# A change to a kernel

A Trainium2 kernel in Tile. Each change is traced through the code before it is run; then its result is given, and at the end why.

## The inputs

From the reference program:

~~~python
D_MODEL = 1024
BATCH = 1
SEQ = 256
DEPTH = 1
MEM_LEN = 256
SSM_WIDTH = 512
SSM_GROUP = 16
SSM_GROUPS = SSM_WIDTH // SSM_GROUP
SSM_STATE = 64
DSA_HEADS = 8
DSA_HEAD_DIM = 64
IDX_HEADS = 4
IDX_DIM = 64
IDX_TOPK_MAX = 256
Q_BLOCK = 128
MEM_HEADS = 4
MEM_HEAD_DIM = 128
N_BRANCHES = 3
ROPE_THETA = 10000.0
N_GROUPS = 4
EXPERTS_PER_GROUP = 8
N_EXPERTS = N_GROUPS * EXPERTS_PER_GROUP
TOP_K_EXPERTS = 2
EXPERT_FF = 512
EPS = 1e-6
IN_SPLITS = (SSM_WIDTH, DSA_HEADS * DSA_HEAD_DIM, DSA_HEAD_DIM, DSA_HEAD_DIM, IDX_HEADS * IDX_DIM, IDX_DIM, IDX_HEADS, MEM_HEADS * MEM_HEAD_DIM, N_BRANCHES * D_MODEL)
IN_COLS = sum(IN_SPLITS)
kernel_name = 'hybrid_s5_dsa_memxattn_hmoe'
F32 = jnp.float32
~~~

The reference program's inputs, by name, type and shape:

~~~text
x: float32 [1, 256, 1024]
mem: float32 [1, 256, 1024]
positions: int32 [1, 256]
g_mix: float32 [1, 1024]
g_mem: float32 [1, 1024]
w_in: float32 [1, 1024, 5060]
lam_re: float32 [1, 32, 64]
lam_im: float32 [1, 32, 64]
log_dt: float32 [1, 32]
b_re: float32 [1, 32, 64, 16]
b_im: float32 [1, 32, 64, 16]
c_re: float32 [1, 32, 16, 64]
c_im: float32 [1, 32, 16, 64]
d_skip: float32 [1, 512]
w_glu: float32 [1, 512, 512]
g_q: float32 [1, 64]
g_k: float32 [1, 64]
g_qm: float32 [1, 128]
g_km: float32 [1, 128]
w_mem_kv: float32 [1, 1024, 1024]
w_up_ssm: float32 [1, 512, 1024]
w_up_dsa: float32 [1, 512, 1024]
w_up_mem: float32 [1, 512, 1024]
w_out: float32 [1, 1024, 1024]
g_ffn: float32 [1, 1024]
w_group: float32 [1, 1024, 4]
b_group: float32 [1, 4]
w_expert: float32 [1, 1024, 32]
b_expert: float32 [1, 4, 8]
w_gate: float32 [1, 32, 1024, 512]
w_up: float32 [1, 32, 1024, 512]
w_down: float32 [1, 32, 512, 1024]
~~~

## The kernel

This version passes the check below. Parts that the changes do not touch are left out, as marked.

~~~python
from contextlib import ExitStack
import numpy as np
import concourse.bass as bass
import concourse.tile as tile
from concourse import mybir
from concourse._compat import with_exitstack
F32 = mybir.dt.float32
F32R = mybir.dt.float32r
BF16 = mybir.dt.bfloat16
I32 = mybir.dt.int32
I16 = mybir.dt.int16
U16 = mybir.dt.uint16
AF = mybir.ActivationFunctionType
ALU = mybir.AluOpType
AX = mybir.AxisListType
PSUM = bass.MemoryType.PSUM
D = 1024
T = 256
EPS = 1e-6
NE = 32
FF = 512
CAP = 32
# ... lines 23 to 26 left out
CW2 = float((np.array([TWO_PI - CW1], np.float32).view(np.uint32) & np.uint32(0xFFFFF000)).view(np.float32)[0])
CW3 = TWO_PI - CW1 - CW2
NEG = -3.0e38
MARK = -3.4e38
# ... lines 31 to 36 stand in the diff
def _offsets(widths):
    off, o = {}, 0
    for k, w in widths.items():
# ... lines 40 to 51 stand in the diff
    dbg = dbg or {}
    V, G, S, PE, SP = nc.vector, nc.gpsimd, nc.scalar, nc.tensor, nc.sync
    def dump(name, ap):
        if name in dbg:
            SP.dma_start(dbg[name], ap)
    def dump_sum(name, hi, lo):
        if name in dbg:
            t = sl(23, 0, 1024, b=4, t=T)
            V.tensor_tensor(t, hi, lo, ALU.add)
            SP.dma_start(dbg[name], t)
    pool = ctx.enter_context(tc.tile_pool(name="pool", bufs=1))
    arena = pool.tile([128, len(FIXED), SLOT], F32, name="arena")
    cur = {}
    def new(s, dt=F32):
# ... lines 66 to 71 stand in the diff
        n = int(np.prod(shape))
        v = misc[:, used[0]:used[0] + n]
        used[0] += n
        assert used[0] <= MISC, used[0]
        return v if len(shape) == 1 else v.rearrange("p (a b) -> p a b", a=shape[0])
    def sl(s, off, n, /, **dims):
        v = (cur[s] if s in GEN else arena[:, FIXED.index(s)])[:, off:off + n]
        if dims:
            names = list(dims)
            v = v.rearrange("p (" + " ".join(names) + ") -> p " + " ".join(names), **{k: dims[k] for k in names[:-1]})
        return v
    def ec(k):
        return early[:, E_OFF[k][0]:E_OFF[k][1]]
    ident, iota, halfpi = ec("ident"), ec("iota"), ec("halfpi")
# ... lines 86 to 93 left out
    def at():
        return AT.tile([128, 512], F32, tag="at", name="at")
    x_tok = sl(0, 0, 2048, t=2, d=D)
    for s_ in (1, 2, 3, 4):
        new(s_, F32R)
    for s_ in (5, 6, 13, 18, 24):
        new(s_)
    hT = [sl(s, 0, 2048, k=8, t=T) for s in (1, 2)]
    mT = [sl(s, 0, 2048, k=8, t=T) for s in (3, 4)]
    xT_raw, mT_raw = sl(5, 0, 2048, k=8, t=T), sl(6, 0, 2048, k=8, t=T)
    RAW, SPL = (7, 8, 9), (10, 11, 12)
# ... lines 105 to 111 left out
    def pair_of(n):
        if n not in made:
            new(places[n], F32R)
            made[n] = [sl(places[n], 1024 * i, 1024, k=4, t=T) for i in range(2)]
        return made[n]
    toks = [sl(*at_, 1024, t=2, c=512) for at_ in ((0, 0), (0, 1024), (13, 1024))]
    qT, qiT = sl(14, 0, 1024, k=4, t=T), sl(14, 1024, 512, k=2, t=T)
    kbd = sl(14, 1536, 512)
    a_tok, kibd, sneg = sl(15, 0, 904, t=2, c=452), sl(15, 904, 512), sl(15, 1416, 512, t=2, s=T)
    kmT, qmT = sl(16, 0, 1024, k=4, t=T), sl(16, 1024, 1024, k=4, t=T)
    vm, uT = sl(17, 0, 1024, t=2, c=512), sl(17, 1024, 1024, k=4, t=T)
    lC, lAB = sl(18, 0, 1024).rearrange("p (g k h) -> p g k h", g=16, k=2), \
        sl(18, 1024, 1024).rearrange("p (q w s) -> p q w s", q=4, w=2)
    mem_tok = sl(22, 0, 2048, t=2, d=D)
    sms = [sl(22, 1024 * i, 1024, h=4, s=T) for i in range(2)]
# ... lines 127 to 134 stand in the diff
    def job(name, lhs, srcs, w, evac):
        j = dict(name=name, lhs=lhs, srcs=srcs, w=w, evac=evac, kts=4 * len(srcs), w2={}, ps=None, done=False)
        jobs.append(j)
        for i in range(2 * len(srcs)):
            if i % 2 == 0:
                halves_q.append((j, i // 2))
            quarters.append((j, i, len(halves_q) - 1))
        return j
    nload = [0]
    def load_half(n):
# ... lines 145 to 151 stand in the diff
            return
        j, i, hc = quarters[q]
        load_half(hc)
        w = j["w"]
        src = sl(RAW[hc % 3], 2 * w * (i % 2), 2 * w)
        new(SPL[q % 3], F32R)
# ... lines 158 to 164 stand in the diff
        j, i, _ = quarters[q]
        if j["ps"] is None:
            j["ps"] = [pj() for _ in range(2)]
# ... lines 168 to 176 stand in the diff
                PE.matmul(ps, lhsT=lh, rhs=lo[:, k], start=False, stop=False)
                PE.matmul(ps, lhsT=ll, rhs=hi[:, k], start=False, stop=kt == j["kts"] - 1)
        if 2 * i + 2 == j["kts"]:
# ... lines 180 to 182 left out
            j["done"] = True
    rx, rm, rxh = mi(2), mi(2), mi(2)
    def scaled(dst, r):
# ... lines 186 to 188 left out
    def gated(n, nh):
        def ev(tt, ps):
            S.activation(gate(n)[:, tt, 512 * nh:512 * nh + 512], ps, AF.Tanh, scale=rxh[:, tt:tt + 1])
        return ev
    def halves(ap):
        return [ap[:, 0:4, :], ap[:, 4:8, :]]
# ... lines 195 to 197 left out
    def merge(n, nh, first):
        def ev(tt, ps):
            gt = gate(n)[:, tt, 512 * nh:512 * nh + 512]
            m = mg[:, tt, 512 * nh:512 * nh + 512]
            if first:
                V.scalar_tensor_tensor(m, gt, 1.0, ps, ALU.add, ALU.mult)
            else:
                V.scalar_tensor_tensor(gt, gt, 1.0, ps, ALU.add, ALU.mult)
                (V if n == "s" else G).tensor_tensor(m, m, gt, ALU.add)
        return ev
    def glu_ev(tt, ps):
        S.activation(tg[:, tt, :], ps, AF.Tanh, scale=0.5)
    def out_ev(nh):
        def ev(tt, ps):
            xs = x_tok[:, tt, 512 * nh:512 * nh + 512]
            V.scalar_tensor_tensor(xs, ps, 0.5, xs, ALU.mult, ALU.add)
        return ev
    Ju = job("u", hT, halves(A["w_u"]), 512, scaled(toks[0], rx))
    Ja = job("a", hT, halves(A["w_a"]), 452, scaled(a_tok, rx))
    Jq = job("q", hT, halves(A["w_q"]), 512, scaled(toks[1], rx))
# ... lines 218 to 245 stand in the diff
    def sumsq(dst, src):
        for tt in range(2):
            S.activation(junk, src[:, tt, :], AF.Square, accum_out=dst[:, tt:tt + 1])
    def inv_sqrt(v, n):
# ... lines 250 to 258 stand in the diff
    def reduce_angle(a, k):
        V.tensor_scalar(k, a, 1.0 / TWO_PI, MAGIC, ALU.mult, ALU.add)
        V.tensor_scalar(k, k, MAGIC, None, ALU.subtract)
        for c in (CW1, CW2, CW3):
            V.scalar_tensor_tensor(a, k, -c, a, ALU.mult, ALU.add)
        V.tensor_scalar(a, a, PI_LO, -PI_LO, ALU.min, ALU.max)
    turn, rdec = mi(16), mi(16)
    def ssm_params():
        sc = [sl(23, 520 + 16 * i, 16) for i in range(12)]
        lre, lim = ec("lre"), ec("lim")
        dt, are, th, thk, sth, cth, ar, ai, nn, t1, cr, ci = sc
# ... lines 270 to 276 left out
        S.activation(cth, thk, AF.Sin, scale=-1.0, bias=halfpi)
# ... lines 278 to 296 left out
        t2 = sl(21, 1024, 256, g=16, h=16)
# ... lines 298 to 314 left out
    for n_, nm in enumerate("qki"):
        rope_t[nm] = [sl(23, 768 + 256 * n_ + 128 * i, 128, t=2, c=64) for i in range(2)]
    def positions():
        V.tensor_copy(pc_f, posc)
        def parts(src, n, o):
            r = src.bitcast(U16).rearrange("p (n two) -> p n two", two=2)
            s = src.bitcast(I16).rearrange("p (n two) -> p n two", two=2)
            lo, hi = sl(13, o, n), sl(13, o + n, n)
# ... lines 323 to 327 left out
        for tt in range(2):
# ... lines 329 to 336 left out
        for tt in range(2):
            V.tensor_scalar_mul(ang[:, tt, :], ec("inv"), pc_f[:, tt:tt + 1])
# ... lines 339 to 341 left out
        S.activation(cos_t, angk, AF.Sin, scale=-1.0, bias=halfpi)
# ... lines 343 to 367 left out
    def head_rms(src, nh, dh, sq, slot, gb=None):
# ... lines 369 to 376 left out
    def cols(tt):
        return slice(tt * 128, tt * 128 + 128)
    def transposed(src, n):
        ps = tp()
# ... lines 381 to 386 left out
    def tables(hb):
# ... lines 388 to 393 left out
        G.tensor_scalar(k, k, 1.0, -MAGIC, ALU.mult, ALU.add)
        G.tensor_tensor(m, m, k, ALU.subtract)
        S.activation(b["st"], m, AF.Sin, scale=6.283185)
        S.activation(b["ct"], m, AF.Abs)
        S.activation(b["ct"], b["ct"], AF.Sin, scale=-6.283185, bias=halfpi)
    def ssm():
        yield from ssm_params()
        tables(0)
# ... lines 402 to 409 stand in the diff
            blk, rp = hb // 2, hb % 2
            if rp == 0:
                ps = tp()
                for w in range(2):
# ... lines 414 to 422 stand in the diff
                    PE.matmul(ps[:, 256 * j:256 * j + 256], lhsT=lAB[:, 2 * rp + j, w, :], rhs=uT[:, blk, :],
                              start=True, stop=True)
            RE, IM = (p.rearrange("p (j t) -> p j t", j=2) for p in (RE, IM))
# ... lines 426 to 455 left out
                V.scalar_tensor_tensor(uT[:, blk, :], uT[:, blk, :], ec("dskip")[:, blk:blk + 1], yps[:, 0:T],
                                       ALU.mult, ALU.add)
# ... lines 458 to 460 left out
        hi, lo = pair_of("ysp")
# ... lines 462 to 465 left out
        for tt in range(2):
# ... lines 467 to 469 left out
            hi, lo = (v[:, :, cols(tt)] for v in pair_of("ys"))
# ... lines 471 to 474 left out
    mx, ssum = mi(16), mi(16)
# ... lines 476 to 485 left out
    def p_transposed(sm, PT):
        for kt in range(2):
            ps = tp()
            for j in range(4):
                PE.transpose(ps[:, 128 * j:128 * j + 128], sm[:, j, kt * 128:kt * 128 + 128], ident)
            S.copy(PT[:, kt], ps.rearrange("p (b t) -> p b t", b=4))
    def y_split(n, h, c, ps):
        hi, lo = (v[:, h, c] for v in pair_of("y" + n))
        S.copy(hi, ps)
# ... lines 495 to 504 stand in the diff
        for tt in range(2):
            c = cols(tt)
            qk = sl(22, 512 * tt, 512, h=8, d=64)
            tmp = sl(22, 1024, 512)
            rope(qk[:, 0:5, :], a_tok[:, tt, 128:448].rearrange("p (h d) -> p h d", h=5), rope_t["i"], tt, 5, tmp)
            G.tensor_copy(qk[:, 5, :], qk[:, 4, :])
# ... lines 511 to 524 left out
        for tt in range(2):
# ... lines 526 to 541 left out
        for tt in range(2):
# ... lines 543 to 550 left out
        dump("sneg", sneg)
        yield Jq
        for tt in range(2):
            src = toks[1][:, tt, :].rearrange("p (h d) -> p h d", h=8)
            head_rms(src, 8, 64, sl(22, 512 * tt, 512), tt)
            yield 1.5
            qr = sl(22, 512 * tt, 512, h=8, d=64)
# ... lines 558 to 565 stand in the diff
            for h4 in range(2):
                sm, PT = sms[h4], PTs[h4]
                m = mx[:, 8 + 4 * h4:12 + 4 * h4]
                for i in range(2):
                    ps = at()
                    PE.matmul(ps, lhsT=qT[:, 2 * h4 + i, cols(tt)], rhs=kbd, start=True, stop=True)
                    for o in range(2):
                        V.tensor_tensor_reduce(sm[:, 2 * i + o, :], ps[:, 256 * o:256 * o + 256], sneg[:, tt, :], 1.0,
# ... lines 574 to 580 left out
                for i in range(2):
                    for o in range(2):
                        for kt in range(2):
                            PE.matmul(ps[64 * o:64 * o + 64, i, :], lhsT=v_tok[:, kt, :], rhs=PT[:, kt, 2 * i + o, :],
                                      start=kt == 0, stop=kt == 1)
                y_split("d", slice(2 * h4, 2 * h4 + 2), cols(tt), ps)
                yield 0.4
        dump_sum("ydT", *pair_of("yd"))
        for J, tok, dst, g in ((Jkm, toks[0], kmT, "gkm"), (Jqm, toks[2], qmT, "gqm")):
            yield J
            for tt in range(2):
# ... lines 592 to 602 stand in the diff
                    PE.matmul(ps[:, 256 * i:256 * i + 256], lhsT=qmT[:, 2 * h2 + i, cols(tt)], rhs=kmT[:, 2 * h2 + i, :],
                              start=True, stop=True)
                pv = ps.rearrange("p (h s) -> p h s", h=2)
                V.tensor_reduce(m[:, 2 * h2:2 * h2 + 2], pv, AX.X, ALU.max)
                S.copy(sm[:, 2 * h2:2 * h2 + 2, :], pv)
# ... lines 608 to 623 stand in the diff
                new(s_, F32R)
                mgT.append(sl(s_, 0, 2048, k=8, t=T))
        for tt in range(2):
            ps = transposed(mg[:, tt, 512 * nh:512 * nh + 512], 4).rearrange("p (b t) -> p b t", b=4)
# ... lines 628 to 634 stand in the diff
            if not ready:
                return
            g = min(ready, key=lambda g: g[1])
            try:
                r = next(g[0])
            except StopIteration:
                gens.remove(g)
                continue
            if isinstance(r, dict):
                g[2] = r
            else:
                g[1] += r
                g[2] = None
                budget -= r
    def drain(gen_done):
        while any(g[0] is gen_done for g in gens):
            n = len(gens)
# ... lines 652 to 663 stand in the diff
        s = RING[n % len(RING)]
        new(s)
        chunk_at[n] = sl(s, 0, SLOT)
        return chunk_at[n]
    def feed(upto):
        while fed[0] < min(upto, len(allc)):
            c = allc[fed[0]]
# ... lines 671 to 680 stand in the diff
            g = next((g for g in gens if g[0] is gen), None)
            if g is None or (g[2] is not None and not g[2]["done"]):
                return
            try:
                r = next(gen)
            except StopIteration:
                gens.remove(g)
                return
            g[2] = r if isinstance(r, dict) else None
    x2T_ = []
    def x2_T(nh):
        if not x2T_:
            new(24)
            x2T_.append(sl(24, 0, 2048, k=8, t=T))
        x2T = x2T_[0]
# ... lines 696 to 812 stand in the diff
    PE.matmul(pps[:, 1, :], lhsT=lc("tri"), rhs=asg_f[:, 1, :], start=False, stop=True)
# ... lines 814 to 820 stand in the diff
    cmax, nro = mi(1)[0:1], mi(1)[0:1].bitcast(I32)
    V.tensor_reduce(cmax, cps, AX.X, ALU.max)
    V.tensor_scalar(cmax, cmax, 1.0 / CAP, -0.5 / CAP - 0.5, ALU.mult, ALU.add)
    V.tensor_scalar(cmax, cmax, MAGIC, None, ALU.add)
# ... lines 825 to 864 stand in the diff
                    PE.matmul(gu[32 * q:32 * q + 32, :], lhsT=xe[:, kt, 32 * j:32 * j + 32],
                              rhs=w[:, kt % 4, 256 * (q % 2):256 * (q % 2) + 256], start=kt == 0, stop=kt == 7,
# ... lines 867 to 919 stand in the diff
    def rows8(m):
        return np.ascontiguousarray(m.reshape(128, 8, -1))
    def tiles(m):
        return np.ascontiguousarray(m.reshape(-1, 128, m.shape[1]).transpose(1, 0, 2))
    def rep(v):
        return np.broadcast_to(v.reshape(1, -1), (128, v.size))
    def pairs(m):
        m = m.reshape(16, 2, *m.shape[1:])
        return np.moveaxis(m, 0, 2).reshape(128, 16, *m.shape[3:])
# ... lines 929 to 942 stand in the diff
    }
    cr, ci = (i[n][0].transpose(0, 2, 1) for n in ("c_re", "c_im"))
    bc = [pairs(m).reshape(128, -1) for m in (i["b_re"][0], i["b_im"][0], cr, ci)]
# ... lines 946 to 951 stand in the diff
        "w_qm": rows8(w[:, 1476:1988]),
        "w_g": np.stack([rows8(w[:, 1988 + 512 * j:1988 + 512 * j + 512]) for j in range(6)]),
        "w_km": rows8(i["w_mem_kv"][0][:, :512]), "w_vm": rows8(i["w_mem_kv"][0][:, 512:]),
        "w_glu": tiles(i["w_glu"][0]),
# ... lines 956 to 962 stand in the diff
def kernel(**inputs):
    import concourse.bacc as bacc
    from concourse.bass_utils import run_bass_kernel_spmd
    arrays = layout(**inputs)
    nc = bacc.Bacc("TRN2", target_bir_lowering=False, num_devices=1)
# ... lines 968 to 974 stand in the diff
~~~

## The check

Each version is built for the chip and then run in the instruction-level simulator with its race detector on. The run must end, and the outputs must be finite and agree with the reference within bounds. A version can fail by a data race, a semaphore race, a deadlock, NaN or inf, wrong values, a read of memory that it has not written, or a refusal by the build. The simulator fills memory that was never written with NaN and refuses most reads of bytes that still belong to an earlier tile. Tile gives a tile its slot at its first write; tiles of one tag take their slots in the order in which the code first writes them, while other ready work may be reordered; a deadlock over slots is found when the kernel is built.

## Change 1, to the kernel above

~~~diff
--- before.py
+++ after.py
@@ -31,6 +31,7 @@
 THR = -3.35e38
 MS = 128.0 ** -0.5
 SLOT = 2048
+PAR = dict(b=[3.4], pm=4, a0=0.0, s0=0.0, m0=5.0, warm=12)
 NSLOT = 25
 GEN = (1, 2, 3, 4, 5, 6, 10, 11, 12, 13, 18, 24)
 FIXED = [s for s in range(NSLOT) if s not in GEN]
@@ -40,12 +41,12 @@
         off[k] = (o, o + w)
         o += w
     return off, o
-_EARLY = dict(gmix=8, gmem=8, halfpi=1, mask4=4, dskip=4, lre=16, lim=16, ldt=16, inv=32, iota=256, ident=128, gq=64,
+_EARLY = dict(halfpi=1, mask4=4, dskip=4, lre=16, lim=16, ldt=16, inv=32, iota=256, ident=128, gq=64,
               gk=64, gqm=128, gkm=128)
-_LATE = dict(gffn=8, bias=36, wr=288, tri=128, ones=128)
+_LATE = dict(gffn=8, gff=8, bias=36, wr=288, tri=128, ones=128)
 E_OFF, E_END = _offsets(_EARLY)
 L_OFF, L_END = _offsets(_LATE)
-MISC = 7 * 256 - E_END
+MISC = 7 * 256 - E_END - 16
 @with_exitstack
 def hybrid_kernel(ctx: ExitStack, tc: tile.TileContext, A: dict, out: bass.AP, dbg=None):
     nc = tc.nc
@@ -66,6 +67,7 @@
         if s in GEN:
             cur[s] = pool.tile([128, SLOT], dt, tag=f"s{s}", name=f"s{s}")
     early = pool.tile([128, E_END], F32, name="early")
+    g8 = pool.tile([128, 2, 8], F32, name="g8")
     misc = pool.tile([128, MISC], F32, name="misc")
     used = [0]
     def mi(*shape):
@@ -127,8 +129,13 @@
     PTs = [sl(23, 1024 * i, 1024).rearrange("p (k h q) -> p k h q", k=2, h=4) for i in range(2)]
     caus, cneg = sl(24, 0, 512, t=2, s=T), sl(24, 512, 512, t=2, s=T)
     Zp = [sl(24, 1024 + 512 * i, 512).rearrange("p (g r h) -> p g r h", g=16, r=2) for i in range(2)]
-    SP.dma_start(early, A["early"])
+    SP.dma_start(g8, A["g8"])
     SP.dma_start(xT_raw[:, 0:4], A["xT"][:, 0:4])
+    warm = sl(24, 0, 512).bitcast(BF16)
+    G.memset(warm, 0.0)
+    wps = at()
+    for _ in range(PAR["warm"]):
+        PE.matmul(wps, lhsT=warm[:, 0:128], rhs=warm[:, 0:512], start=True, stop=True)
     jobs = []
     quarters = []
     halves_q = []
@@ -145,7 +152,11 @@
         while nload[0] <= n and nload[0] < len(halves_q):
             j, i = halves_q[nload[0]]
             dst = sl(RAW[nload[0] % 3], 0, 4 * j["w"], k=4, w=j["w"])
-            SP.dma_start(dst, j["srcs"][i])
+            if nload[0] == 0:
+                for k in range(0, 4, 2):
+                    SP.dma_start(dst[:, k:k + 2], j["srcs"][i][:, k:k + 2])
+            else:
+                SP.dma_start(dst, j["srcs"][i])
             nload[0] += 1
     def split(q):
         if q >= len(quarters):
@@ -158,7 +169,7 @@
         hi, lo = (sl(SPL[q % 3], 1024 * n, 2 * w) for n in range(2))
         j["w2"][i] = [v.rearrange("p (k w) -> p k w", k=2) for v in (hi, lo)]
         S.copy(hi, src)
-        (G if q % 4 == 3 else V).tensor_tensor(lo, src, hi, ALU.subtract)
+        (G if q % PAR['pm'] == PAR['pm'] - 1 else V).tensor_tensor(lo, src, hi, ALU.subtract)
         if i % 2 == 1:
             load_half(hc + 3)
     def product(q):
@@ -168,9 +179,10 @@
         w = j["w"]
         hi, lo = j["w2"][i]
         lhs = j["lhs"]() if callable(j["lhs"]) else j["lhs"]
-        for k in range(2):
-            kt = 2 * i + k
-            for tt in range(2):
+        last = 2 * i + 2 == j["kts"]
+        for k, tt in [(k, tt) for tt in range(2) for k in range(2)] if last else \
+                [(k, tt) for k in range(2) for tt in range(2)]:
+                kt = 2 * i + k
                 ps = j["ps"][tt][:, :w]
                 lh, ll = (lhs[n][:, kt, tt * 128:tt * 128 + 128] for n in range(2))
                 PE.matmul(ps, lhsT=lh, rhs=hi[:, k], start=kt == 0, stop=False)
@@ -218,28 +230,32 @@
     Jkm = job("km", mT, halves(A["w_km"]), 512, scaled(toks[0], rm))
     Jvm = job("vm", mT, halves(A["w_vm"]), 512, scaled(vm, rm))
     Jqm = job("qm", hT, halves(A["w_qm"]), 512, scaled(toks[2], rx))
-    for n, b in (("d", 1), ("m", 2), ("s", 0)):
-        for nh in range(2):
-            Jgate = job("g" + n, hT, halves(A["w_g"][2 * b + nh]), 512, gated(n, nh))
-    Jd = [job("d", lambda: pair_of("yd"), [A["w_upb"][1, nh]], 512, merge("d", nh, True)) for nh in range(2)]
+    def gates(n, b):
+        return [job("g" + n, hT, halves(A["w_g"][2 * b + nh]), 512, gated(n, nh)) for nh in range(2)]
+    def ups(n, b):
+        return [job(n, lambda: pair_of("y" + n), [A["w_upb"][b, nh]], 512, merge(n, nh, n == "d")) for nh in range(2)]
+    Jgd, Jgm = gates("d", 1), gates("m", 2)
+    Jd, Jm = ups("d", 1), ups("m", 2)
+    Jgs = gates("s", 0)
     Jglu = job("glu", lambda: pair_of("ysp"), [A["w_glu"]], 512, glu_ev)
-    Jm = [job("m", lambda: pair_of("ym"), [A["w_upb"][2, nh]], 512, merge("m", nh, False)) for nh in range(2)]
-    Js = [job("s", lambda: pair_of("ys"), [A["w_upb"][0, nh]], 512, merge("s", nh, False)) for nh in range(2)]
+    Js = ups("s", 0)
     Jo = [job("o", mgT, halves(A["w_o"][nh]), 512, out_ev(nh)) for nh in range(2)]
     load_half(0)
     SP.dma_start(xT_raw[:, 4:8], A["xT"][:, 4:8])
     load_half(1)
+    SP.dma_start(early, A["early"])
     SP.dma_start(x_tok, A["x"].rearrange("(t p) d -> p t d", p=128))
+    posr, posc = sl(23, 256, 256).bitcast(I32), sl(23, 512, 2).bitcast(I32)
+    SP.dma_start(sl(21, 0, 1024), A["ssm_bc"])
     load_half(2)
-    posr, posc = sl(23, 256, 256).bitcast(I32), sl(23, 512, 2).bitcast(I32)
     SP.dma_start(posr, A["pos_row"])
     SP.dma_start(posc, A["pos_col"])
     bre, bim, cre, cim = (sl(21, 256 * i, 256, g=16, h=16) for i in range(4))
-    SP.dma_start(sl(21, 0, 1024), A["ssm_bc"])
     SP.dma_start(mT_raw, A["memT"])
     SP.dma_start(mem_tok, A["mem"].rearrange("(t p) d -> p t d", p=128))
     def split_T(dst, raw, g):
         for k in range(8):
+            yield 0.4
             S.activation(dst[0][:, k], raw[:, k], AF.Copy, scale=g[:, k:k + 1])
             V.scalar_tensor_tensor(dst[1][:, k], raw[:, k], g[:, k:k + 1], dst[0][:, k], ALU.mult, ALU.subtract)
     junk = sl(23, 1536, 512).bitcast(BF16)
@@ -250,9 +266,9 @@
         V.tensor_scalar(v, v, 1.0 / n, EPS, ALU.mult, ALU.add)
         S.activation(v, v, AF.Sqrt)
         V.reciprocal(v, v)
-    split_T(hT, xT_raw, ec("gmix"))
-    split(0)
-    split(1)
+    for n_, _ in enumerate(split_T(hT, xT_raw, g8[:, 0])):
+        if n_ in (1, 3):
+            split(n_ // 2)
     sumsq(rx, x_tok)
     inv_sqrt(rx, D)
     V.tensor_scalar_mul(rxh, rx, 0.5)
@@ -402,8 +418,8 @@
         yield Ju
         for tt in range(2):
             ps = transposed(toks[0][:, tt, :], 4)
-            V.tensor_copy(uT[:, :, cols(tt)], ps.rearrange("p (b t) -> p b t", b=4))
-        yield 1.3
+            S.copy(uT[:, :, cols(tt)], ps.rearrange("p (b t) -> p b t", b=4))
+        yield 0.1
         yps = None
         for hb in range(8):
             b = hbuf[hb % 2]
@@ -414,9 +430,9 @@
                     PE.transpose(ps[:, 128 * w:128 * w + 128], Zp[w].rearrange("p g r h -> p (g r h)")[
                         :, 128 * blk:128 * blk + 128], ident)
                 for q in range(4):
-                    V.tensor_scalar_mul(lAB[:, q].rearrange("p w s -> p (w s)"), ps[:, 0:256],
-                                        ec("mask4")[:, q:q + 1])
-                yield 1.4
+                    S.activation(lAB[:, q].rearrange("p w s -> p (w s)"), ps[:, 0:256], AF.Copy,
+                                 scale=ec("mask4")[:, q:q + 1])
+                yield 0.1
             RE, IM = at(), at()
             for w, ps in ((0, RE), (1, IM)):
                 for j in range(2):
@@ -495,10 +511,6 @@
         V.tensor_tensor(lo, ps, hi, ALU.subtract)
     def attention():
         yield from positions()
-        split_T(mT, mT_raw, ec("gmem"))
-        sumsq(rm, mem_tok)
-        inv_sqrt(rm, D)
-        yield 3.0
         G.memset(kbd, 0.0)
         G.memset(kibd, 0.0)
         yield Ja
@@ -558,8 +570,8 @@
             rope(qr, src, rope_t["q"], tt, 8, sl(22, 1024 + 512 * tt, 512))
             yield 1.9
             ps = transposed(sl(22, 512 * tt, 512), 4)
-            V.tensor_copy(qT[:, :, cols(tt)], ps.rearrange("p (b t) -> p b t", b=4))
-            yield 0.6
+            S.copy(qT[:, :, cols(tt)], ps.rearrange("p (b t) -> p b t", b=4))
+            yield 0.1
         dump("qT", qT)
         v_tok = a_tok[:, :, 64:128]
         for tt in range(2):
@@ -592,11 +604,12 @@
                 head_rms(tok[:, tt, :].rearrange("p (h d) -> p h d", h=4), 4, 128, sl(22, 512 * tt, 512), tt, ec(g))
                 yield 1.4
                 ps = transposed(tok[:, tt, :], 4)
-                V.tensor_copy(dst[:, :, cols(tt)], ps.rearrange("p (b t) -> p b t", b=4))
-                yield 0.6
+                S.copy(dst[:, :, cols(tt)], ps.rearrange("p (b t) -> p b t", b=4))
+                yield 0.1
         yield Jvm
-        for tt in range(2):
-            sm, PT, m = sms[tt], PTs[tt], mx[:, 8 + 4 * tt:12 + 4 * tt]
+        PT = sl(23, 0, 2048).rearrange("p (k h q) -> p k h q", k=2, h=4)
+        for tt in range(2):
+            sm, m = sms[tt], mx[:, 8 + 4 * tt:12 + 4 * tt]
             for h2 in range(2):
                 ps = at()
                 for i in range(2):
@@ -608,16 +621,22 @@
                 yield 0.6
             softmax(sm, m, MS)
             yield 0.5
-            p_transposed(sm, PT)
+            p_transposed(sm, PT[:, :, :, cols(tt)])
             yield 0.1
-            ps = at().rearrange("p (h t) -> p h t", h=4)
-            for h in range(4):
+        for h2 in range(2):
+            ps = at().rearrange("p (h t) -> p h t", h=2)
+            for i in range(2):
+                h = 2 * h2 + i
                 for kt in range(2):
-                    PE.matmul(ps[:, h, :], lhsT=vm[:, kt, 128 * h:128 * h + 128], rhs=PT[:, kt, h, :], start=kt == 0,
+                    PE.matmul(ps[:, i, :], lhsT=vm[:, kt, 128 * h:128 * h + 128], rhs=PT[:, kt, h, :], start=kt == 0,
                               stop=kt == 1)
-            y_split("m", slice(0, 4), cols(tt), ps)
+            y_split("m", slice(2 * h2, 2 * h2 + 2), slice(0, T), ps)
             yield 0.6
         dump_sum("ymT", *pair_of("ym"))
+    def memory():
+        sumsq(rm, mem_tok)
+        inv_sqrt(rm, D)
+        yield from split_T(mT, mT_raw, g8[:, 1])
     def merged_T(nh):
         if not mgT:
             for s_ in (5, 6):
@@ -628,7 +647,7 @@
             o = [mgT[n][:, 4 * nh:4 * nh + 4, cols(tt)] for n in range(2)]
             S.copy(o[0], ps)
             V.tensor_tensor(o[1], ps, o[0], ALU.subtract)
-    gens = [[attention(), 0.0, None], [ssm(), 0.0, None]]
+    gens = [[attention(), PAR['a0'], None], [ssm(), PAR['s0'], None], [memory(), PAR['m0'], None]]
     def advance(budget):
         while budget > 0:
             ready = [g for g in gens if g[2] is None or g[2]["done"]]
@@ -652,12 +671,14 @@
             advance(0.1)
             if len(gens) == n and all(g[2] is not None and not g[2]["done"] for g in gens):
                 return
-    RING = (1, 2, 19, 20, 21, 15, 23, 13, 3, 4, 7, 8, 9, 10, 11, 12, 5, 6, 24)
-    def chunks(src):
+    RING = (15, 23, 13, 3, 1, 2, 19, 20, 21, 18, 4, 16, 7, 8, 9, 10, 11, 12, 5, 6, 24)
+    def chunks(src, by_columns=False):
         g, u = (src(n).rearrange("(p k) f -> p k f", k=8) for n in ("w_gate", "w_up"))
         d = src("w_down").rearrange("(h b p) d -> p h b d", h=2, b=2)
-        return [v[:, 4 * i:4 * i + 4, :] for i in range(2) for v in (g, u)] + [d[:, i] for i in range(2)]
-    allc = [c for e in range(NE) for c in chunks(lambda n: A[n][e])]
+        dc = src("w_down").rearrange("(f p) d -> p f d", p=128)
+        return [v[:, 4 * i:4 * i + 4, :] for i in range(2) for v in (g, u)] + \
+            ([dc[:, :, 512 * i:512 * i + 512] for i in range(2)] if by_columns else [d[:, i] for i in range(2)])
+    allc = [c for e in range(NE) for c in chunks(lambda n: A[n][e], e == NE - 1)]
     fed = [0]
     chunk_at = {}
     def place(n):
@@ -671,10 +692,9 @@
             SP.dma_start(place(fed[0]).rearrange("p (k w) -> p k w", k=c.shape[1]), c)
             fed[0] += 1
     late = sl(14, 0, L_END)
-    gfr = sl(14, 1024, 1024)
     def lc(k):
         return late[:, L_OFF[k][0]:L_OFF[k][1]]
-    att, stt = gens[0][0], gens[1][0]
+    att, stt, mmt = (g[0] for g in gens)
     x_back = [False]
     def finish(gen):
         while True:
@@ -696,117 +716,94 @@
         for tt in range(2):
             ps = transposed(x_tok[:, tt, 512 * nh:512 * nh + 512], 4).rearrange("p (b t) -> p b t", b=4)
             (S.copy if tt else V.tensor_copy)(x2T[:, 4 * nh:4 * nh + 4, cols(tt)], ps)
+    ssq4 = mi(4)
+    def x2_half(nh):
+        x2_T(nh)
+        for tt in range(2):
+            S.activation(sl(22, 0, 512), x_tok[:, tt, 512 * nh:512 * nh + 512], AF.Square,
+                         accum_out=ssq4[:, 2 * nh + tt:2 * nh + tt + 1])
+    def logits(nh):
+        for kt in range(4 * nh, 4 * nh + 4):
+            PE.matmul(lps, lhsT=wr[:, kt, :], rhs=x2T_[0][:, kt, :], start=kt == 0, stop=kt == 7)
     for q in range(len(quarters)):
         j, i, _ = quarters[q]
+        if j is Jkm and i == 0:
+            finish(mmt)
         if j is Jd[0] and i == 0:
             finish(att)
             SP.dma_start(x_tok, A["x"].rearrange("(t p) d -> p t d", p=128))
             SP.dma_start(late, A["late"])
-            SP.dma_start(gfr, A["g_row"])
-        if j is Jglu and i == 0:
-            finish(stt)
-        if j is Js[0] and i == 0:
+            wr = lc("wr").rearrange("p (k w) -> p k w", k=8)
+            G.tensor_tensor(wr, wr, lc("gffn").unsqueeze(2).to_broadcast([128, 8, 36]), ALU.mult)
+        if j is Jglu and i == 0 or j is Js[0] and i == 0:
             finish(stt)
         if j is Jo[0] and i == 2:
             merged_T(1)
+            feed(12)
         split(q + 2)
         product(q)
         if gens:
-            advance(2.4 if q % 4 == 1 else 1.3)
+            advance(PAR['b'][min(q // 8, len(PAR['b']) - 1)] - (0 if q % PAR['pm'] == PAR['pm'] - 1 else 1.13))
         if j is Js[1] and i == 0:
             merged_T(0)
-        if j is Jo[1] and i == 0:
-            x2_T(0)
-        if j is Jd[0] and i == 0:
-            feed(2)
-        if j is Jm[0] and i == 0:
-            feed(7)
-        if j is Js[0] and i == 0:
-            feed(9)
-        if j is Jo[0] and i == 0:
-            feed(10)
-    feed(18)
+        if j is Jo[1] and i == 1:
+            x2_half(0)
+        for jj, n in ((Jd[1], 1), (Jgs[0], 4), (Jglu, 9), (Js[0], 10), (Jo[0], 11)):
+            if j is jj and i == 0:
+                feed(n)
+    feed(20)
     dump("x2", x_tok)
-    rto = [0]
-    new(18)
+    rto = [600]
     def rt(*shape):
         n = 2 * int(np.prod(shape, initial=1))
-        v = sl(18, rto[0], n)
+        v = sl(14, rto[0], n)
         rto[0] += n
-        assert rto[0] <= 1024
+        assert rto[0] <= 1216
         if not shape:
             return v
         names = ["t", "a", "b"][:1 + len(shape)]
         return v.rearrange("p (" + " ".join(names) + ") -> p " + " ".join(names), t=2,
                            **({"a": shape[0]} if len(shape) > 1 else {}))
-    ssq = rt()
-    for tt in range(2):
-        S.activation(sl(17, 0, 1024), x_tok[:, tt, :], AF.Square, accum_out=ssq[:, tt:tt + 1])
-    inv_sqrt(ssq, D)
-    r2 = ssq
-    x2_T(1)
-    wr = lc("wr").rearrange("p (k w) -> p k w", k=8)
-    V.tensor_tensor(wr, wr, lc("gffn").unsqueeze(2).to_broadcast([128, 8, 36]), ALU.mult)
+    r2, lgp, lst, mk = rt(), rt(16), rt(8), rt(16)
+    elr, lst2, elp = rt(32), rt(8), rt(16)
+    for t in (lgp, lst, lst2, elp):
+        G.memset(t, -1.0e30)
     lps = pj()[0:36, 0:256]
-    for kt in range(8):
-        PE.matmul(lps, lhsT=wr[:, kt, :], rhs=x2T_[0][:, kt, :], start=kt == 0, stop=kt == 7)
-    lgT = sl(17, 1024, 256)[0:36]
+    logits(0)
+    x2_half(1)
+    V.tensor_tensor(r2, ssq4[:, 0:2], ssq4[:, 2:4], ALU.add)
+    inv_sqrt(r2, D)
+    logits(1)
+    feed(21)
+    lgT = sl(22, 1024, 256)[0:36]
     V.tensor_copy(lgT, lps)
-    lg = rt(36)
     tps = tp()[:, 0:72].rearrange("p (t w) -> p t w", t=2)
     for tt in range(2):
         PE.transpose(tps[:, tt, :], lgT[:, cols(tt)], ident[0:36, 0:36])
-        V.scalar_tensor_tensor(lg[:, tt, :], tps[:, tt, :], r2[:, tt:tt + 1], lc("bias"), ALU.mult, ALU.add)
-    dump("lg", lg)
-    h2 = sl(16, 0, 2048, t=2, d=D)
-    for tt in range(2):
-        V.scalar_tensor_tensor(h2[:, tt, :].rearrange("q (k p) -> q p k", k=8),
-                               x_tok[:, tt, :].rearrange("q (p k) -> q p k", k=8), r2[:, tt:tt + 1],
-                               gfr.rearrange("q (p k) -> q p k", k=8), ALU.mult, ALU.mult)
-    gl, el = lg[:, :, 0:4], lg[:, :, 4:36].rearrange("p t (g e) -> p t g e", g=4)
-    gm, ge, gsum, oh, idx = rt(), rt(4), rt(), rt(4), rt()
-    i4 = iota[:, 0:4].unsqueeze(1).to_broadcast([128, 2, 4])
+        V.scalar_tensor_tensor(lgp[:, tt, 0:4], tps[:, tt, 0:4], r2[:, tt:tt + 1], lc("bias")[:, 0:4], ALU.mult, ALU.add)
+        V.scalar_tensor_tensor(elr[:, tt], tps[:, tt, 4:36], r2[:, tt:tt + 1], lc("bias")[:, 4:36], ALU.mult, ALU.add)
     def b_(t, n):
         return t.unsqueeze(2).to_broadcast([128, 2, n])
-    V.tensor_reduce(gm, gl, AX.X, ALU.max)
-    V.tensor_tensor(ge, gl, b_(gm, 4), ALU.subtract)
-    S.activation(ge, ge, AF.Exp)
-    V.tensor_reduce(gsum, ge, AX.X, ALU.add)
-    V.reciprocal(gsum, gsum)
-    V.tensor_scalar(oh, ge, 1.0, -99.0, ALU.is_ge, ALU.mult)
-    V.tensor_tensor(oh, oh, i4, ALU.add)
-    V.tensor_reduce(idx, oh, AX.X, ALU.min)
-    V.tensor_scalar(idx, idx, 99.0, None, ALU.add)
-    V.tensor_tensor(oh, i4, b_(idx, 4), ALU.is_equal)
-    esel, etmp = rt(8), rt(4, 8)
-    V.tensor_tensor(etmp, el, oh.unsqueeze(3).to_broadcast([128, 2, 4, 8]), ALU.mult)
-    V.tensor_reduce(esel, etmp.rearrange("p t g e -> p t e g"), AX.X, ALU.add)
-    em, ex = rt(), rt(16)
-    V.tensor_reduce(em, esel, AX.X, ALU.max)
-    V.tensor_tensor(esel, esel, b_(em, 8), ALU.subtract)
-    G.memset(ex, -5.0)
-    S.activation(ex[:, :, 0:8], esel, AF.Exp)
-    top, pair, mk, esum = rt(8), rt(8), rt(16), rt()
-    G.memset(pair, -5.0)
+    gl, el = lgp[:, :, 0:4], elr.rearrange("p t (g e) -> p t g e", g=4)
+    oh = rt(4)
+    V.tensor_reduce(lst[:, :, 0], gl, AX.X, ALU.max)
     for tt in range(2):
-        V.max(out=top[:, tt, :], in_=ex[:, tt, 0:8])
-    V.tensor_copy(pair[:, :, 0:2], top[:, :, 0:2])
+        V.match_replace(out=mk[:, tt, :], in_to_replace=lst[:, tt, :], in_values=lgp[:, tt, :], imm_value=MARK)
+    V.tensor_scalar(oh, mk[:, :, 0:4], THR, None, ALU.is_le)
+    ohb = oh.unsqueeze(3).to_broadcast([128, 2, 4, 8])
+    etmp, top, sel = rt(4, 8), rt(8), rt(8)
+    V.tensor_tensor(etmp, el, ohb, ALU.mult)
+    V.tensor_reduce(elp[:, :, 0:8], etmp.rearrange("p t g e -> p t e g"), AX.X, ALU.add)
     for tt in range(2):
-        V.match_replace(out=mk[:, tt, :], in_to_replace=pair[:, tt, :], in_values=ex[:, tt, :], imm_value=-9.0)
-    sel, wsel = rt(8), rt(8)
-    V.tensor_scalar(sel, mk[:, :, 0:8], -8.0, None, ALU.is_le)
-    V.tensor_tensor(esum, top[:, :, 0], top[:, :, 1], ALU.add)
-    V.reciprocal(esum, esum)
-    V.tensor_tensor(esum, esum, gsum, ALU.mult)
-    V.tensor_tensor(wsel, ex[:, :, 0:8], b_(esum, 8), ALU.mult)
-    V.tensor_tensor(wsel, wsel, sel, ALU.mult)
+        V.max(out=top[:, tt, :], in_=elp[:, tt, 0:8])
+    V.tensor_copy(lst2[:, :, 0:2], top[:, :, 0:2])
+    for tt in range(2):
+        V.match_replace(out=mk[:, tt, :], in_to_replace=lst2[:, tt, :], in_values=elp[:, tt, :], imm_value=MARK)
+    V.tensor_scalar(sel, mk[:, :, 0:8], THR, None, ALU.is_le)
     asg, cw, slot = rt(4, 8), rt(4, 8), rt(32)
-    ohb = oh.unsqueeze(3).to_broadcast([128, 2, 4, 8])
     V.tensor_tensor(asg, ohb, sel.unsqueeze(2).to_broadcast([128, 2, 4, 8]), ALU.mult)
-    V.tensor_tensor(cw, ohb, wsel.unsqueeze(2).to_broadcast([128, 2, 4, 8]), ALU.mult)
     asg_f = asg.rearrange("p t g e -> p t (g e)")
     cw_f = cw.rearrange("p t g e -> p t (g e)")
-    dump("cw", cw_f)
     pps = tp()[:, 0:64].rearrange("p (t e) -> p t e", t=2)
     PE.matmul(pps[:, 0, :], lhsT=lc("tri"), rhs=asg_f[:, 0, :], start=True, stop=True)
     PE.matmul(pps[:, 1, :], lhsT=lc("ones"), rhs=asg_f[:, 0, :], start=True, stop=False)
@@ -814,7 +811,21 @@
     V.tensor_scalar(slot, asg_f, 1.0, -1000.0, ALU.subtract, ALU.mult)
     V.tensor_tensor(slot, slot, pps, ALU.add)
     dump("slot", slot)
-    both = sl(17, 1280, 32)
+    def weights_of_tokens():
+        ge, ex, gsum, esum = rt(4), rt(8), rt(), rt()
+        V.tensor_tensor(ge, gl, b_(lst[:, :, 0], 4), ALU.subtract)
+        S.activation(ge, ge, AF.Exp)
+        V.tensor_reduce(gsum, ge, AX.X, ALU.add)
+        V.tensor_tensor(ex, elp[:, :, 0:8], b_(top[:, :, 0], 8), ALU.subtract)
+        S.activation(ex, ex, AF.Exp)
+        V.tensor_tensor(ex, ex, sel, ALU.mult)
+        V.tensor_reduce(esum, ex, AX.X, ALU.add)
+        V.tensor_tensor(esum, esum, gsum, ALU.mult)
+        V.reciprocal(esum, esum)
+        V.tensor_tensor(ex, ex, b_(esum, 8), ALU.mult)
+        V.tensor_tensor(cw, ohb, ex.unsqueeze(2).to_broadcast([128, 2, 4, 8]), ALU.mult)
+        dump("cw", cw_f)
+    both = sl(22, 1280, 32)
     V.tensor_tensor(both, asg_f[:, 0, :], asg_f[:, 1, :], ALU.add)
     cps = at()[0:1, 0:32]
     PE.matmul(cps, lhsT=lc("ones")[:, 0:1], rhs=both, start=True, stop=True)
@@ -825,40 +836,49 @@
     V.tensor_scalar(cmax, cmax, MAGIC, None, ALU.subtract)
     V.tensor_copy(nro, cmax)
     pp.close()
-    XG = ctx.enter_context(tc.tile_pool(name="XG", bufs=1, space=PSUM))
-    GU = ctx.enter_context(tc.tile_pool(name="GU", bufs=2, space=PSUM))
-    DN = ctx.enter_context(tc.tile_pool(name="DN", bufs=1, space=PSUM))
-    T2 = ctx.enter_context(tc.tile_pool(name="T2", bufs=1, space=PSUM))
-    CB = ctx.enter_context(tc.tile_pool(name="CB", bufs=2, space=PSUM))
-    def group(n, slots, cws, weights, done):
+    ACC = ctx.enter_context(tc.tile_pool(name="ACC", bufs=1, space=PSUM))
+    W4 = ctx.enter_context(tc.tile_pool(name="W4", bufs=4, space=PSUM))
+    acc = ACC.tile([128, 2, D], F32, name="acc")
+    gff = mi(8)
+    V.tensor_copy(gff, lc("gff"))
+    def w4():
+        return W4.tile([128, 512], F32, tag="w4", name="w4")
+    Dm, Cm = (sl(14, 1216 + 256 * i, 256).rearrange("p (t e s) -> p t e s", t=2, e=4) for i in range(2))
+    Df, Cf = (v.rearrange("p t e s -> p t (e s)") for v in (Dm, Cm))
+    Y = sl(22, 0, 1024)
+    def group(n, slots, cws, weights, done, first=False, last=False, extra=False, before_combine=None):
         b = n % 2
-        Dm, Cm = (sl(18, 1024 + 512 * b + 256 * i, 256).rearrange("p (t e s) -> p t e s", t=2, e=4) for i in range(2))
         sb = slots.unsqueeze(3).to_broadcast([128, 2, 4, CAP])
+        ib = iota[:, 0:CAP].unsqueeze(1).to_broadcast([128, 4, CAP])
+        for tt in range(2):
+            V.tensor_tensor(Cm[:, tt], ib, sb[:, tt], ALU.is_equal)
+            V.tensor_scalar_mul(Df[:, tt], Cf[:, tt], r2[:, tt:tt + 1])
+        xe = sl(17, 1024 * b, 1024, k=8, s=128)
+        for k4 in range(2):
+            xg = w4().rearrange("p (k s) -> p k s", k=4)
+            for k in range(4):
+                for tt in range(2):
+                    PE.matmul(xg[:, k, :], lhsT=x_tok[:, tt, 4 * k4 + k::8], rhs=Df[:, tt, :], start=tt == 0,
+                              stop=tt == 1)
+            V.tensor_tensor(xe[:, 4 * k4:4 * k4 + 4], xg,
+                            gff[:, 4 * k4:4 * k4 + 4].unsqueeze(2).to_broadcast([128, 4, 128]), ALU.mult)
+        if before_combine is not None:
+            before_combine()
         cwb = cws.unsqueeze(3).to_broadcast([128, 2, 4, CAP])
-        for tt in range(2):
-            ib = iota[:, 0:CAP].unsqueeze(1).to_broadcast([128, 4, CAP])
-            V.tensor_tensor(Dm[:, tt], ib, sb[:, tt], ALU.is_equal)
-            V.tensor_tensor(Cm[:, tt], Dm[:, tt], cwb[:, tt], ALU.mult)
-        xg = XG.tile([128, 8, 128], F32, tag="xg", name="xg")
-        Df = Dm.rearrange("p t e s -> p t (e s)")
-        Cf = Cm.rearrange("p t e s -> p t (e s)")
-        for kt in range(8):
-            for tt in range(2):
-                PE.matmul(xg[:, kt, :], lhsT=h2[:, tt, 128 * kt:128 * kt + 128], rhs=Df[:, tt, :], start=tt == 0,
-                          stop=tt == 1)
-        xe = sl(17, 1024 * b, 1024, k=8, s=128)
-        V.tensor_copy(xe[:, 0:4], xg[:, 0:4])
-        S.copy(xe[:, 4:8], xg[:, 4:8])
-        ctp = T2.tile([128, 2, 128], F32, tag="t2", name="t2")
-        for tt in range(2):
+        ctp = w4()[:, 0:256].rearrange("p (t q) -> p t q", t=2)
+        for tt in range(2):
+            V.tensor_tensor(Cm[:, tt], Cm[:, tt], cwb[:, tt], ALU.mult)
             PE.transpose(ctp[:, tt, :], Cf[:, tt, :], ident)
         CT = sl(14, 256 * b, 256, t=2, q=128)
         V.tensor_copy(CT, ctp)
-        Y = sl(22, 1024 * b, 1024)
+        def combine(nh):
+            for tt in range(2):
+                PE.matmul(acc[:, tt, 512 * nh:512 * nh + 512], lhsT=CT[:, tt, :], rhs=Y[:, 512 * nh:512 * nh + 512],
+                          start=first, stop=last)
         for j in range(4):
             jb = j % 2
             wt = weights(j)
-            gu = GU.tile([128, 256], F32, tag="gu", name="gu")
+            gu = w4()[:, 0:256]
             for kt in range(8):
                 for q in range(4):
                     w = wt[2 * (kt // 4) + q // 2].rearrange("p (k w) -> p k w", k=4)
@@ -867,53 +887,72 @@
                               tile_position=(0, 32 * q))
                 if kt % 4 == 3:
                     done(j, kt // 4 * 2 + 2)
-            sg, hid = sl(14, 512 + 256 * jb, 256), sl(14, 1024 + 256 * jb, 256)[0:64]
+            sg, hid = sl(22, 1024 + 256 * jb, 256), sl(22, 1536 + 256 * jb, 256)[0:64]
             S.activation(sg[64:128, :], gu[0:64, :], AF.Silu)
             V.tensor_tensor(hid, gu[64:128, :], sg[64:128, :], ALU.mult)
-            htp = T2.tile([128, 2, 64], F32, tag="t2", name="t2")
+            htp = w4()[:, 0:128].rearrange("p (b s) -> p b s", b=2)
             for k in range(2):
                 PE.transpose(htp[:, k, :], hid[:, 128 * k:128 * k + 128], ident[0:64, 0:64])
-            hd = sl(14, 1536 + 128 * jb, 128, b=2, s=64)
+            hd = sl(14, 1728 + 128 * jb, 128, b=2, s=64)
             V.tensor_copy(hd, htp)
-            dn = DN.tile([128, 256], F32, tag="dn", name="dn")
-            for h in range(2):
-                w = wt[4 + h].rearrange("p (b d) -> p b d", b=2)
-                for k in range(2):
-                    for q in range(4):
-                        PE.matmul(dn[32 * q:32 * q + 32, :], lhsT=hd[:, k, 32 * h:32 * h + 32],
-                                  rhs=w[:, k, 256 * q:256 * q + 256], start=h + k == 0, stop=h + k == 2,
-                                  tile_position=(0, 32 * q))
-                done(j, 5 + h)
-            for q in range(4):
+            dn = w4()[:, 0:256]
+            by_columns = last and j == 3 and not extra
+            def put(q):
                 (S.copy if q % 2 else V.tensor_copy)(Y[32 * j:32 * j + 32, 256 * q:256 * q + 256],
                                                      dn[32 * q:32 * q + 32, :])
-        for tt in range(2):
+            for c in range(2):
+                w = wt[4 + c].rearrange("p (b d) -> p b d", b=4 if by_columns else 2)
+                for k in range(4 if by_columns else 2):
+                    h, kb = (k // 2, k % 2) if by_columns else (c, k)
+                    for q in range(2 * c, 2 * c + 2) if by_columns else range(4):
+                        o = 256 * (q % 2) if by_columns else 256 * q
+                        PE.matmul(dn[32 * q:32 * q + 32, :], lhsT=hd[:, kb, 32 * h:32 * h + 32], rhs=w[:, k, o:o + 256],
+                                  start=h + kb == 0, stop=h + kb == 2, tile_position=(0, 32 * q))
+                done(j, 5 + c)
+                if by_columns:
+                    put(2 * c)
+                    put(2 * c + 1)
+                    combine(c)
+                    for tt in range(2):
+                        a = slice(512 * c, 512 * c + 512)
+                        V.tensor_tensor(res[:, tt, a], x_tok[:, tt, a], acc[:, tt, a], ALU.add)
+                        (SP if tt else nc.scalar).dma_start(out[128 * tt:128 * tt + 128, a], res[:, tt, a])
+            if not by_columns:
+                for q in range(4):
+                    put(q)
+        if not by_columns:
             for nh in range(2):
-                cb = CB.tile([128, 512], F32, tag="cb", name="cb")
-                PE.matmul(cb, lhsT=CT[:, tt, :], rhs=Y[:, 512 * nh:512 * nh + 512], start=True, stop=True)
-                a = x_tok[:, tt, 512 * nh:512 * nh + 512]
-                V.tensor_tensor(a, a, cb, ALU.add)
-    feed(len(RING))
+                combine(nh)
+        if extra:
+            V.tensor_tensor(res, res, acc, ALU.add)
+    def late_weights(e0, j):
+        ws = []
+        for i, c in enumerate(chunks(lambda n: A[n][bass.ds(e0 + j, 1)].rearrange("o a b -> (o a) b"))):
+            s_ = SPARE[i]
+            new(s_)
+            ws.append(sl(s_, 0, SLOT))
+            SP.dma_start(ws[-1].rearrange("p (k w) -> p k w", k=c.shape[1]), c)
+        return ws
     for g in range(8):
+        if g == 7:
+            SPARE = [RING[n % len(RING)] for n in range(len(allc) - len(RING), len(allc) - len(RING) + 7)]
+            new(SPARE[6])
+            res = sl(SPARE[6], 0, SLOT, t=2, d=D)
         group(g, slot[:, :, 4 * g:4 * g + 4], cw_f[:, :, 4 * g:4 * g + 4],
               lambda j: [chunk_at[6 * (4 * g + j) + i] for i in range(6)],
-              lambda j, i: feed(6 * (4 * g + j) + i + len(RING)))
-    def late_weights(e0, j):
-        out = []
-        for i, c in enumerate(chunks(lambda n: A[n][bass.ds(e0 + j, 1)].rearrange("o a b -> (o a) b"))):
-            out.append(place(6 * j + i))
-            SP.dma_start(out[-1].rearrange("p (k w) -> p k w", k=c.shape[1]), c)
-        return out
+              lambda j, i: feed(6 * (4 * g + j) + i + len(RING)),
+              first=g == 0, last=g == 7, before_combine=weights_of_tokens if g == 0 else None)
     rounds = nc.values_load(nro[0:1, 0:1], min_val=0, max_val=T // CAP - 1)
     with tc.For_i(0, rounds, 1):
         with tc.For_i(0, NE, 4) as e0:
-            rot = sl(14, 1792, 144).rearrange("p (k t e) -> p k t e", k=2, t=2)
+            rot = sl(14, 512, 72).rearrange("p (t e) -> p t e", t=2)
             for k, t in enumerate((slot, cw_f)):
-                V.tensor_copy(rot[:, k, :, 0:32], t)
-                V.tensor_scalar(rot[:, k, :, 32:36], t[:, :, 0:4], -float(CAP) if k == 0 else 0.0, None, ALU.add)
-                V.tensor_copy(t, rot[:, k, :, 4:36])
-            group(0, slot[:, :, 28:32], cw_f[:, :, 28:32], lambda j: late_weights(e0, j), lambda j, i: None)
-    SP.dma_start(out.rearrange("(t p) d -> p t d", p=128), x_tok)
+                V.tensor_copy(rot[:, :, 0:32], t)
+                V.tensor_scalar(rot[:, :, 32:36], t[:, :, 0:4], -float(CAP) if k == 0 else 0.0, None, ALU.add)
+                V.tensor_copy(t, rot[:, :, 4:36])
+            group(0, slot[:, :, 28:32], cw_f[:, :, 28:32], lambda j: late_weights(e0, j), lambda j, i: None,
+                  first=True, last=True, extra=True)
+        SP.dma_start(out.rearrange("(t p) d -> p t d", p=128), res)
 def layout(**i):
     i = {k: np.asarray(v) for k, v in i.items()}
     w = i["w_in"][0]
@@ -929,14 +968,13 @@
     p = np.arange(128)
     f = np.float32
     s = {
-        "gmix": i["g_mix"][0].reshape(128, 8), "gmem": i["g_mem"][0].reshape(128, 8),
         "halfpi": np.full((128, 1), np.pi / 2, f), "mask4": (p[:, None] // 32 == np.arange(4)).astype(f),
         "dskip": i["d_skip"][0].reshape(4, 128).T, "lre": pairs(i["lam_re"][0]), "lim": pairs(i["lam_im"][0]),
         "ldt": pairs(np.repeat(i["log_dt"][0][:, None], 64, 1)),
         "inv": rep(f(1.0) / (f(10000.0) ** (np.arange(0, 64, 2, dtype=f) / f(64)))), "iota": rep(np.arange(256, dtype=f)),
         "ident": np.eye(128, dtype=f), "gq": rep(i["g_q"][0]), "gk": rep(i["g_k"][0]), "gqm": rep(i["g_qm"][0]),
         "gkm": rep(i["g_km"][0]),
-        "gffn": i["g_ffn"][0].reshape(8, 128).T,
+        "gff": i["g_ffn"][0].reshape(128, 8), "gffn": i["g_ffn"][0].reshape(8, 128).T,
         "bias": rep(np.concatenate([i["b_group"][0].ravel(), i["b_expert"][0].ravel()])),
         "wr": tiles(np.concatenate([i["w_group"][0], i["w_expert"][0]], 1)).reshape(128, -1),
         "tri": np.triu(np.ones((128, 128), f), 1), "ones": np.ones((128, 128), f),
@@ -946,6 +984,7 @@
     pos = i["positions"][0]
     r = {
         "early": np.concatenate([s[k] for k in _EARLY], 1), "late": np.concatenate([s[k] for k in _LATE], 1),
+        "g8": np.stack([i["g_mix"][0].reshape(128, 8), i["g_mem"][0].reshape(128, 8)], 1),
         "ssm_bc": np.concatenate(bc, 1), "x": i["x"][0], "xT": rows8(i["x"][0].T), "mem": i["mem"][0],
         "memT": rows8(i["mem"][0].T), "pos_row": np.broadcast_to(pos[None], (128, T)), "pos_col": pos.reshape(2, 128).T,
         "w_u": rows8(w[:, 0:512]), "w_q": rows8(w[:, 512:1024]), "w_a": rows8(w[:, 1024:1476]),
@@ -956,7 +995,6 @@
         "w_upb": np.stack([np.stack([tiles(i[n][0][:, 512 * h:512 * h + 512]) for h in range(2)])
                            for n in ("w_up_ssm", "w_up_dsa", "w_up_mem")]),
         "w_o": np.stack([tiles(i["w_out"][0][:, 512 * h:512 * h + 512]) for h in range(2)]),
-        "g_row": rep(i["g_ffn"][0]),
         "w_gate": i["w_gate"][0], "w_up": i["w_up"][0], "w_down": i["w_down"][0],
     }
     return {k: np.ascontiguousarray(v) for k, v in r.items()}
@@ -968,7 +1006,7 @@
     aps = {n: nc.dram_tensor(n, a.shape, mybir.dt.from_np(a.dtype), kind="ExternalInput").ap()
            for n, a in arrays.items()}
     out = nc.dram_tensor("out_0_dram", (T, D), F32, kind="ExternalOutput").ap()
-    with tile.TileContext(nc) as tc:
+    with tile.TileContext(nc, schedule_with_timeline_sim=True) as tc:
         hybrid_kernel(tc, aps, out)
     r = run_bass_kernel_spmd(nc, [arrays], core_ids=[0])
     return np.asarray(r.results[0]["out_0_dram"]).reshape(1, T, D)
~~~

### Trace

1. The diff in order:
- `PAR` is added. `gmix` and `gmem` leave `_EARLY`, `gff` joins `_LATE`, and `MISC` loses 16.
- Tile `g8` is new. Warm-up matmuls run on slot 24 and one `at` bank. The first load is split in two.
- `split` and `product` change engine choice and loop order.
- Jobs are reordered: gates d and m, ups d and m, gates s, glu, ups s. Input DMAs are reordered.
- `split_T` becomes a generator. Memory work moves to a third generator, `memory()`.
- Several PSUM copies move to ScalarE. The memory attention uses one PT over slot 23.
- `RING` has 21 entries. The last expert's `w_down` is cut by columns. Feeds move.
- The router is rewritten with `rt` in slot 14. `h2` and `g_row` go.
- PSUM becomes `ACC` (1) and `W4` (4). The result goes to `res`, and `out` is written per half.
- The layout and a scheduler flag change.

2. Constants. `E_END` was 873 and is now 857, so `MISC` is 1792-857-16 = 919, as before. New `mi` uses are 4+8 = 12 words. Earlier `mi` uses are partly left out, so the total cannot be formed. `g8` adds 64 bytes per partition. Closed as far as the print allows.

3. Is `g8` written before use? `SP.dma_start(g8, A["g8"])` is the first DMA, and layout stacks [128,2,8] on axis 1. `early` is loaded later, but still before the printed reads of `ident` and `halfpi`. Warm: 512 fp32 words are 1024 bf16, memset on GpSimd in SBUF and read as [0:512]. `wps` is written only. Both are legal.

4. `split_T` yields before each k. At `n_`=1, k=0 is done and `split(0)` runs; at 3, `split(1)` runs. The eighth yield is followed by k=7 before the generator ends, so all eight planes are written.

5. Can attention overwrite `mem_tok` (slot 22) before `sumsq(rm, mem_tok)`? The first printed overwrite is `qk = sl(22, ...)` after `yield Ja`. `Ja` covers q=4..7. Budgets through q=6 are 2.27·3+3.4+2.27·3 = 17.02. `memory` starts at 5.0 and `advance` takes the smallest cost. Attention and ssm can each pass 5.0 by only one step before it is chosen, near 12 in all, and sooner if either is blocked. The first `next` runs `sumsq`, before `Ja` is done. Its remaining 3.2 of cost finishes early, and `finish(mmt)` at `Jkm` i=0 forces it before mT is used. The scratch `junk` is slot 23 from 1536; the rope tables end at 1536. Whether left-out `positions` lines hold data there is not shown.

6. Memory attention. PT is [p,2,4,256]. `p_transposed(sm, PT[:, :, :, cols(tt)])` writes [128,4,128] per kt, both tt before the product. `ps` is 2x256 fp32 = one bank. Head i=0 completes before i=1's start clears the bits, which loses no data. `y_split` gets [128,2,256] on both sides. Slot 23 rope tables are dead by then.

7. Product order in the last quarter: for tt=0, k=0,1, then tt=1. `stop` falls on the last kt of each bank, and start on kt=0. For glu and ups kts=4, so i=0 still starts. Fine.

8. Job order and feeds. `ups` binds n per call, so the lambdas are right. hT (1,2) is last read by `Jgs`; chunks 4,5 go there at `Jglu` i=0, after it. mT's own use of slot 3 ends with `Jvm`. Slot 18 (lAB) is taken at `Js[0]`, after ssm. Slot 16 comes after `merged_T(1)`. Chunks in 15, 23 and 13 are now fed at `Jd[1]` and `Jgs[0]`, before ssm must be finished. Does ssm still use them? Printed ssm lines use 17, 18, 21 and 23 at 520..712 (parameters only). `places`, gate slots and hbuf are left out; nothing printed puts a live value there. This stays the weakest point.

9. Router space: `late` ends at 596 and `rt` starts at 600. The sum is 2+32+16+32+64+16+32+8+64+16+16+64+64+64 = 490, plus 28 in `weights_of_tokens`: 1118, under 1216. Dm/Cm take 1216..1728 and hd 1728..1984. CT 0..512 overwrites `late`, but tri and ones are read before and `gff` is copied first. rot 512..584 is below 600.

10. Router values. `lst` is -1e30 except the maximum; `match_replace` marks that entry, and the padding matches land at 4..15, unread. For experts two are marked. The weight is exp(l-top)·sel/(sum·gsum), the old formula. Padding is memset, so no unwritten byte is read. `logits(0)` reads planes 0..3, written by `x2_half(0)`; `logits(1)` follows `x2_half(1)`. Slot 24 is refilled by `feed(21)` only afterwards.

11. Group. `x_tok[:, tt, 4*k4+k::8]` has 128 columns, d=8p+k, matching `(p k) f` and `gff` reshape(128,8). Df is onehot·r2, formed before Cm is multiplied by cw. `cw` is written by `before_combine` before that read.

12. PSUM: acc is 8 KiB = 4 banks, W4 4 banks, total 8. Each (tt,nh) owns a bank, start only at g=0, so no other `first_mm` (the Trainium skill's PSUM page: it clears a bank by quadrants) reaches the running sums. dn quadrants are separate too.

13. Last expert: dc is [128,4,512] and f=2h+b matches h=k//2, kb=k%2. Columns 512c+256(q%2) = 256q. `put` fills row block j=3 of that half, then `combine(c)` reads the whole half. Correct.

14. `res`: SPARE is n=171..177, indices 3..9: 3,1,2,19,20,21,18. Chunk 177 (expert 29) sits in 18. At the end of g=6 fed is 6·27+6+21 = 189, so chunk 177 already has its tile when `new(18)` is called. `res` is first written at g=7 j=3, after expert 29's reads. Chunks 189..191 use 15,23,13. No slot cycle.

15. Extra rounds: x_tok is no longer modified, so gathers stay right; acc restarts, `res` accumulates, and `out` is rewritten after the earlier DMAs, an order Tile tracks over the DRAM tensor and the loop. late_weights uses the uncut layout, matching `by_columns` false. The scheduler flag alters only the order of ready work.

16. No printed line yields a fault. The riskiest new access is early reuse of 15, 23 and 13 while ssm runs; for `mem_tok`, the cost order and `finish(mmt)` close it. The forecast is a pass, with doubt on the unseen slot map.

Verdict before the run: it passes the check (chance of passing: 77 in 100).

### Result

The version passed the check.

## Why change 1 passed

A near version deadlocked:

~~~text
DeadlockException: Deadlock detected!
Tile s10_4796 (needed by I-4736, BassTileLoopBlock from kernel.py::940) is waiting for a slot of tag 's10' (without tag= or offset=, a tile's tag is its name) of pool 'pool' (bufs=1); all of that tag's slots are held by s10_4509.
If the tiles on a line above must be live at the same time, raise bufs= for their tag or give some of them another tag.
  line 1007, in kernel: with tile.TileContext(nc, schedule_with_timeline_sim=True) as tc:
~~~

From that version to this one (the hunks that bear on the fault; 3 others are left out):

~~~diff
--- before.py
+++ after.py
@@ -877,6 +877,4 @@
                           start=first, stop=last)
         for j in range(4):
-            if between is not None and j == 2:
-                between()
             jb = j % 2
             wt = weights(j)
@@ -935,21 +934,24 @@
             SP.dma_start(ws[-1].rearrange("p (k w) -> p k w", k=c.shape[1]), c)
         return ws
-    SPARE = [RING[n % len(RING)] for n in range(len(allc) - len(RING) - 9, len(allc) - len(RING) - 3)]
-    def more_rounds():
-        rounds = nc.values_load(nro[0:1, 0:1], min_val=0, max_val=T // CAP - 1)
-        with tc.For_i(0, rounds, 1):
-            with tc.For_i(0, NE, 4) as e0:
-                rot = sl(14, 512, 72).rearrange("p (t e) -> p t e", t=2)
-                for k, t in enumerate((slot, cw_f)):
-                    V.tensor_copy(rot[:, :, 0:32], t)
-                    V.tensor_scalar(rot[:, :, 32:36], t[:, :, 0:4], -float(CAP) if k == 0 else 0.0, None, ALU.add)
-                    V.tensor_copy(t, rot[:, :, 4:36])
-                group(0, slot[:, :, 28:32], cw_f[:, :, 28:32], lambda j: late_weights(e0, j), lambda j, i: None)
     for g in range(8):
+        if g == 7:
+            SPARE = [RING[n % len(RING)] for n in range(len(allc) - len(RING), len(allc) - len(RING) + 7)]
+            new(SPARE[6])
+            res = sl(SPARE[6], 0, SLOT, t=2, d=D)
         group(g, slot[:, :, 4 * g:4 * g + 4], cw_f[:, :, 4 * g:4 * g + 4],
               lambda j: [chunk_at[6 * (4 * g + j) + i] for i in range(6)],
               lambda j, i: feed(6 * (4 * g + j) + i + len(RING)),
-              first=g == 0, last=g == 7, between=more_rounds if g == 7 else None,
-              before_combine=weights_of_tokens if g == 0 else None)
+              first=g == 0, last=g == 7, before_combine=weights_of_tokens if g == 0 else None)
+    rounds = nc.values_load(nro[0:1, 0:1], min_val=0, max_val=T // CAP - 1)
+    with tc.For_i(0, rounds, 1):
+        with tc.For_i(0, NE, 4) as e0:
+            rot = sl(14, 512, 72).rearrange("p (t e) -> p t e", t=2)
+            for k, t in enumerate((slot, cw_f)):
+                V.tensor_copy(rot[:, :, 0:32], t)
+                V.tensor_scalar(rot[:, :, 32:36], t[:, :, 0:4], -float(CAP) if k == 0 else 0.0, None, ALU.add)
+                V.tensor_copy(t, rot[:, :, 4:36])
+            group(0, slot[:, :, 28:32], cw_f[:, :, 28:32], lambda j: late_weights(e0, j), lambda j, i: None,
+                  first=True, last=True, extra=True)
+        SP.dma_start(out.rearrange("(t p) d -> p t d", p=128), res)
 def layout(**i):
     i = {k: np.asarray(v) for k, v in i.items()}
~~~

The risky place is the slot choice for the runtime rounds. Weight chunks are prefetched 21 ahead, so opening the loop too early takes a slot that a chunk still needs.

In the near version `between()` opened the loop before j=2 of group 7. Its SPARE was chunks 162..167, which gives slots 10, 11, 12, 5, 6, 24. By then `done` for j=1 had run `feed(6*29+6+21)`, so all 192 chunks were placed. Chunk 183 (183 mod 21 = 15, slot 10) belongs to expert 30, read at j=2 after the loop. `new(10)` inside the loop block needs that slot, whose release waits for a reader behind the block. The message says this: a tile needed by `BassTileLoopBlock` waits for tag `s10`, bufs=1, held by `s10_4509`. That this tile is chunk 183 is likely; the message does not name the chunk.

Here the loop stands after `for g in range(8)`, so every chunk's reader precedes it. SPARE is 3, 1, 2, 19, 20, 21 for weights and 18 for `res`. Chunks 171..177 are the last users of these slots, and experts 28 and 29 read them. `res` is first written at j=3 of group 7. The rule comes from the message and the code.

On a chip. No chip run of this version is shown, and a pass in the simulator leaves that open.

The trace in hindsight. The forecast was right. Step 14 decided it: it placed chunk 177 in slot 18, put the `res` write after expert 29's reads and found no cycle. It did not say that the loop now follows every chunk's reader, the fact the near run turns on.

Step 8 is false: "Printed ssm lines use 17, 18, 21 and 23". They also use `toks[0]` (slot 0) and `Zp` (slot 24).

Step 12 is false: "start only at g=0". The extra rounds also pass `first=True`, as step 15 says.

Step 1 is false where it says that `split` and `product` "change engine choice". `PAR['pm']` is 4, so `q % PAR['pm'] == PAR['pm'] - 1` is the old `q % 4 == 3`; only the loop order in `product` changes.

Step 16 claims too much where it lets `finish(mmt)` help to close the `mem_tok` case. That call comes at `Jkm`, after `Ja` is done and attention may already have written slot 22; what bears on it is the cost order together with the `yield Ja` ahead of that write.

Step 8 on slots 15, 23 and 13, step 5's generator costs and scratch use, and step 2's `mi` total rested on left-out lines. The pass settles those doubts for the simulator.

To carry over. When a runtime loop takes tiles from a bufs=1 prefetch ring, list for each slot it takes the last chunk already placed there. Check that this chunk's reader comes before the loop block.
